# A change to a kernel

A Trainium2 kernel in raw Bass. Each change is traced through the code before it is run; then its result is given, and at the end why.

## The inputs

From the reference program:

~~~python
D_MODEL = 1024
BATCH = 1
SEQ = 256
DEPTH = 2
HEAD_DIM = 64
ROPE_THETA = 10000.0
GM_HEADS = D_MODEL // 2 // HEAD_DIM
GM_CHUNK = 128
NSA_HEADS = D_MODEL // 2 // HEAD_DIM
NSA_KV = NSA_HEADS // 4
NSA_HPG = NSA_HEADS // NSA_KV
CMP_LEN = 32
CMP_STRIDE = 16
SEL_BLOCK = 64
SEL_TOPN = 8
WINDOW = 512
Q_BLOCK = 128
POOL_WIDTH = D_MODEL // 2
POOL_WINDOWS = (2, 4, 8, 16)
POOL_GROUP = POOL_WIDTH // len(POOL_WINDOWS)
S5_WIDTH = D_MODEL // 2
S5_GROUP_CH = 16
S5_GROUPS = S5_WIDTH // S5_GROUP_CH
S5_STATE = 64
FFN_DIM = ((8 * D_MODEL // 3 + 255) // 256) * 256
N_EVEN = (DEPTH + 1) // 2
N_ODD = DEPTH // 2
GM_W = GM_HEADS * HEAD_DIM
NSA_W = NSA_HEADS * HEAD_DIM
KV_W = NSA_KV * HEAD_DIM
EVEN_SPLITS = (GM_W, GM_W, NSA_W, KV_W, KV_W, KV_W, KV_W, KV_W, KV_W, 3 * NSA_HEADS)
EVEN_IN = sum(EVEN_SPLITS)
EVEN_OUT = GM_W + NSA_W
ODD_IN = POOL_WIDTH + S5_WIDTH
ODD_OUT = POOL_WIDTH + S5_WIDTH
RMS_EPS = 1e-6
LN_EPS = 1e-5
NEG_INF = -1e30
SEL_FORCE = 1e4
def setup_inputs(seed=0):
    out = dict(first_inputs(seed))
    for name, value in second_inputs(seed + 1).items():
        if name != "x":
            out[name + "_2"] = value
    return out
def setup_inputs(seed=0):
    import zlib
    import numpy as np
    out = dict(_drawn_inputs(seed))
    spreads = {}
    factors = {'hgrn_norm_g_2': 21.609, 'swa_sinks_2': 23.381}
    for name, (base, spread) in spreads.items():
        noise = np.random.default_rng([zlib.crc32(name.encode()), seed]).standard_normal(out[name].shape)
        drawn = base * np.exp(spread * noise) if base else spread * noise
        out[name] = __import__('jax').numpy.asarray(drawn.astype(out[name].dtype))
    for name, factor in factors.items():
        out[name] = (out[name] * factor).astype(out[name].dtype)
    return out
~~~

## The kernel

This version passes the check below. Parts that the changes do not touch are left out, as marked.

~~~python
from contextlib import ExitStack, nullcontext
import numpy as np
import concourse.bass as bass
from concourse import mybir
F32 = mybir.dt.float32
ALU = mybir.AluOpType
ACT = mybir.ActivationFunctionType
AX = mybir.AxisListType
P = 128
T = 256
D = 1024
TT = T // P
KD = D // P
GW = 256
# ... lines 15 to 32 left out
        self.sem, self.base = sem, START
    def advance(self, n):
        self.base += n
class Chain:
    def __init__(self, sem):
        self.sem, self.n = sem, START
# ... lines 39 to 53 left out
def signals(c, *names):
    for n in names:
        if n not in c.sig:
            c.sig[n] = Signal(c.stack.enter_context(c.nc.semaphore(n)))
    return [c.sig[n] for n in names]
def ffn_stage(c, w_gate, w_up, w_down, per_expert, experts=1, mix=None, keep=1.0, add=0.5, ahead=()):
    nc, x, hT, ps = c.nc, c.x, c.hT, c.ps
# ... lines 61 to 72 left out
    mixed = [c.work[:, T * (4 + n):T * (5 + n)] for n in range(4)]
# ... lines 74 to 87 left out
    with nc.Block() as block:
# ... lines 89 to 154 left out
        def _(pe):
            def down(s, h, start=False, stop=False):
                for t in range(TT):
                    for n in range(2):
                        last = nc.tensor.matmul(ps[:, 4 + 2 * t + n, :], hidden[2 * s + h][:, P * t:P * t + P],
                                                wd[s][:, h, 512 * n:512 * n + 512], start=start, stop=stop,
                                                skip_group_check=True)
# ... lines 162 to 197 left out
        self.sem, self.base = signal.sem, signal.base
# ... lines 199 to 218 left out
        self.c, self.gain, self.order, self.settled = c, gain, order, []
# ... lines 220 to 380 left out
        link = lambda ins: c.vchain(dve, ins)
# ... lines 382 to 439 left out
    def advance(self):
        pass
# ... lines 442 to 468 left out
def split_ffn_stage(c, norm, next_norm, w_gate, w_up, w_down, keep=1.0, add=0.5, then=None, tables=None, aside=None):
    nc, x, ps = c.nc, c.x, c.ps
# ... lines 471 to 479 left out
    high, low, made, silu_made, hidden_made, hidden_high, hidden_low, summed, added = signals(
# ... lines 481 to 515 left out
    after = Step(G // 2, 0)
    first, second = [(0, 0, 0, 0), (1, 1, 1, 0)], (2, 0, 2, 0)
    with nullcontext(c.block) as block:
# ... lines 519 to 585 left out
        def _(dve):
            def make_low(u, done=None):
                number, half, third, _ = u
                dve.wait_ge(high.sem, number + (hb + 1))
                if done is not None:
                    dve.wait_ge(made.sem, done)
                nc.vector.tensor_tensor(lows[half], raws[third], highs[third].bitcast(F32), ALU.subtract).then_inc(low.sem, 1)
# ... lines 593 to 607 left out
            def hidden_lows(n, odd):
                for h in range(2):
                    dve.wait_ge(hidden_high.sem, n * 2 + (ihb + h + 1))
                    nc.vector.tensor_tensor(c.hidden_low[:, 2 * odd + h, :], hidden[h],
                                            c.hidden_high[:, 2 * odd + h, :].bitcast(F32), ALU.subtract)\
                        .then_inc(hidden_low.sem, 1)
# ... lines 614 to 657 left out
            for t in range(TT):
                for n in range(2):
                    dve.wait_ge(summed.sem, summed.base + 2 * t + n + 1)
                    xn = x[:, t, 512 * n:512 * n + 512]
                    nc.vector.scalar_tensor_tensor(out=xn, in0=ps[:, 4 + t + 2 * n, :], scalar=add, in1=xn, op0=ALU.mult,
                                                   op1=ALU.add).then_inc(added.sem, 1)
# ... lines 664 to 670 left out
        def _(pe):
# ... lines 672 to 697 left out
            def down(u, n, odd, final=False, fresh=False):
# ... lines 699 to 703 left out
                if final:
                    for h in range(2):
                        pe.wait_ge(hidden_low.sem, n * 2 + (ilb + h + 1))
# ... lines 707 to 712 left out
                for h in range(2):
                    pe.wait_ge(hidden_low.sem, n * 2 + (ilb + h + 1))
# ... lines 715 to 749 left out
def three_passes(nc, out, still, moving, first, last):
    for n, (a, b) in enumerate(((0, 0), (0, 1), (1, 0))):
        ins = nc.tensor.matmul(out, still[a], moving[b], start=first and n == 0, stop=last and n == 2,
                               skip_group_check=True)
    return ins
KV, QN, KN, VSN, GLN, VN, UN_, EA, EB, EVEN_UNITS = 0, 1, 3, 4, 5, 6, 8, 10, 12, 14
# ... lines 756 to 758 left out
def even_stage(c, norm, next_norm, units, e, then):
    nc, ps, x, seg = c.nc, c.ps, c.x, c.seg
# ... lines 761 to 765 left out
    made, taken, taken_dve, high, low, added, x_half = signals(
# ... lines 767 to 769 left out
    filled, shifted, hidden, pe_taken, gelued, second, kept, rotated, ready = signals(
        c, "cmp_filled", "cmp_shifted", "cmp_hidden", "cmp_pe_taken", "cmp_gelued", "cmp_second", "cmp_kept",
        "cmp_rotated", "cmp_ready")
    turned, rscaled, roped, swapped = signals(c, "rope_turned", "rope_scaled", "roped", "k_swapped")
    masked, var_made, root_made, normed, mixed, gm_made, gm_high, gm_low = signals(
        c, "gm_masked", "gm_var_made", "gm_root_made", "gm_normed", "gm_mixed", "gm_made", "gm_high", "gm_low")
    scored, read, biased, exped, factored, weighted, probs, probs_taken, attended, att_high, att_low = signals(
# ... lines 777 to 804 left out
    with nullcontext(c.block) as block:
# ... lines 806 to 824 left out
        def _(pe):
# ... lines 826 to 828 left out
            def project(n):
# ... lines 830 to 832 left out
                ws = [m.rearrange("p (k f) -> p k f", f=f) for m in split(n)]
# ... lines 834 to 846 left out
            def out(n, bank, tiles=range(TT)):
# ... lines 848 to 855 left out
                ws = [m.rearrange("p (k f) -> p k f", k=4) for m in split(n)]
                parts = (c.act_high, c.act_low) if n < EB else (c.hidden_high, c.hidden_low)
                for t in tiles:
# ... lines 859 to 864 left out
                    if t == 0:
                        last.then_inc(added.sem, 1)
# ... lines 867 to 887 left out
            def cmp_rotate():
                pe.wait_ge(kept.sem, kept.base + 1)
                nc.tensor.matmul(ps[:, 6, 0:2 * NCMP].rearrange("p (g n) -> p g n", g=2), e.rotation, kf,
                                 start=True, stop=True).then_inc(rotated.sem, 1)
            def rope_turn(n):
                pe.wait_ge(taken.sem, taken.base + QN + n + 1)
                nc.tensor.matmul(ps[:, 2 + n, :], e.rotation, flat(seg[:, 4 + 2 * n:6 + 2 * n, :]), start=True, stop=True)\
                    .then_inc(turned.sem, 1)
            def mix():
# ... lines 897 to 899 left out
                for b in range(2):
# ... lines 901 to 905 left out
                    last.then_inc(mixed.sem, 1)
            def score(n):
# ... lines 908 to 912 left out
                else:
                    pe.wait_ge(read.sem, read.base + n)
# ... lines 915 to 932 left out
            def attend(n):
# ... lines 934 to 937 left out
                for p in range(2):
                    for j in range(2):
                        for l in range(slabs(n)):
                            at = 512 + P * (b - 1) + HD * g
                            still = e.vT[:, g, :] if b == 0 else c.vtm[:, l, at:at + HD]
                            last = nc.tensor.matmul(
# ... lines 944 to 946 left out
                                skip_group_check=True)
# ... lines 948 to 986 left out
        def _(act):
# ... lines 988 to 1034 left out
            def att_split(g):
                act.wait_ge(attended.sem, attended.base + 6 * g + 6)
                nc.scalar.activation(c.hidden_high[:, 2 * g:2 * g + 2, :], one(6 + g), ACT.Copy).then_inc(att_high.sem, 1)
# ... lines 1038 to 1070 left out
        def _(dve):
            link = lambda ins: c.vchain(dve, ins)
            def make_low(n):
                w = slice(0, width(n))
                dve.wait_ge(high.sem, high.base + n + 1)
                if n >= 2:
                    dve.wait_ge(made.sem, made.base + n - 1)
                nc.vector.tensor_tensor(lows[n % 2][:, w], raws[n % 3][:, w], highs[n % 3][:, w].bitcast(F32), ALU.subtract)\
                    .then_inc(low.sem, 1)
            def add_x(n, bank):
                half = n % 2
                if n >= EB:
                    dve.wait_ge(taken_dve.sem, taken_dve.base + n - EB + 1)
                for t in range(TT):
                    if t == 0:
                        dve.wait_ge(added.sem, added.base + n - EA + 1)
                    else:
                        dve.wait_ge(made.sem, made.base + n + 1)
                    xg = x[:, t, 512 * half:512 * half + 512]
                    last = nc.vector.tensor_tensor(xg, xg, ps[:, bank + t, :], ALU.add)
                    if t == 0 and n >= EB:
                        last.then_inc(x_half.sem, 1)
                last.then_inc(taken_dve.sem, 1)
            def rope_add(n):
                dve.wait_ge(turned.sem, turned.base + n + 1)
# ... lines 1096 to 1106 left out
            def cmp_rope():
                dve.wait_ge(rotated.sem, rotated.base + 1)
# ... lines 1109 to 1129 left out
            def gm_gate(b):
                dve.wait_ge(mixed.sem, mixed.base + b + 1)
# ... lines 1132 to 1135 left out
            def gm_split(i):
                dve.wait_ge(gm_high.sem, gm_high.base + i + 1)
                pair = slice(2 * i, 2 * i + 2)
                nc.vector.tensor_tensor(c.act_low[:, pair, :], gm[:, pair, :], c.act_high[:, pair, :].bitcast(F32),
                                        ALU.subtract).then_inc(gm_low.sem, 1)
            def bias(n):
# ... lines 1142 to 1148 left out
                nc.vector.tensor_tensor(S[n % 3][:, :, 0:nk], src, mask, ALU.add).then_inc(read.sem, 1)
                dve.wait_ge(read.sem, read.base + n + 1)
# ... lines 1151 to 1162 left out
            def att_split(g):
                dve.wait_ge(att_high.sem, att_high.base + g + 1)
                pair = slice(2 * g, 2 * g + 2)
# ... lines 1166 to 1267 left out
def even_mixer(c, norm, next_norm):
    d = c.dram
    wide = [d["l_even_units"][n] for n in range(EVEN_UNITS - 1)]
# ... lines 1271 to 1273 left out
NT = 16
CH = 32
class StateTables:
# ... lines 1277 to 1294 left out
    def vector(self):
# ... lines 1296 to 1305 left out
        link = lambda ins: c.vchain(self.dve, ins)
# ... lines 1307 to 1372 left out
        wide = lambda s: s.unsqueeze(2).to_broadcast([P, NT, CH])
# ... lines 1374 to 1380 left out
        link(V.scalar_tensor_tensor(out=readout[:, 2, :], in0=readout[:, 1, :], scalar=-1.0, in1=readout[:, 2, :],
                                    op0=ALU.mult, op1=ALU.subtract))
# ... lines 1383 to 1395 left out
        while n < T:
            wide = lambda s: s.unsqueeze(2).to_broadcast([P, NT, n])
            tmp = c.work[:, 2 * D:2 * D + NT * n].rearrange("p (a k) -> p a k", a=NT)
            new = slice(n, 2 * n)
            mul(pr[:, :, new], pr[:, :, 0:n], wide(cs))
            if n >= 64:
                yield
            mul(tmp, pi_[:, :, 0:n], wide(sn))
# ... lines 1404 to 1408 left out
            mul(pi_[:, :, new], pi_[:, :, 0:n], wide(cs))
            if n >= 32:
                yield
            mul(tmp, pr[:, :, 0:n], wide(sn))
# ... lines 1413 to 1423 left out
            link(V.tensor_scalar(sn, t1, 2.0, None, ALU.mult))
    def advance(self):
        if self.stages == 2:
            self.reduced.advance(1)
# ... lines 1428 to 1435 stand in the diff
    assert c.ahead and c.split_ahead
    raws, highs, lows = ([c.raw[r] for r in c.raw_order], [c.weight_high[:, s, :] for s in c.high_order],
                         [c.weight_low[:, s, :] for s in c.low_order])
    loaded = signals(c, *("weights_loaded%d" % r for r in c.raw_order))
    made, taken, taken_dve, high, low, x_half = signals(
        c, "product_made", "product_taken", "product_taken_dve", "weight_high_made", "weight_low_dve", "x_half_final")
    next_norm.x_at = lambda t, q, half=x_half, rows=taken_dve, at=(x_half.base, taken_dve.base): (
# ... lines 1443 to 1450 stand in the diff
    two = lambda s: s.rearrange("p (r t) -> p r t", r=2)
    flat = lambda m: m.rearrange("p a n -> p (a n)")
    u = flat(c.vtm)[:, 0:1024].rearrange("p (m t) -> p m t", m=4)
    y = flat(c.vtm)[:, 1024:2048].rearrange("p (m t) -> p m t", m=4)
# ... lines 1455 to 1461 left out
    turned = [c.rowbuf[:, b, :].rearrange("p (e r t) -> p e r t", e=2, r=2) for b in range(2)]
    wide = lambda s, n: phases[s][:, n, :].unsqueeze(1).to_broadcast([P, 2, T])
    one = lambda bank: ps[:, bank, :].rearrange("p (a t) -> p a t", a=2)
    quarter = lambda bank, m: ps[:, bank + m // 2, T * (m % 2):T * (m % 2) + T]
    read_of = lambda m: quarter(4, m)
    pair = lambda m, n: m[:, 2 * n:2 * n + 2, :]
    with nullcontext(c.block) as block:
# ... lines 1469 to 1475 left out
        def _(pe):
# ... lines 1477 to 1479 left out
            def project(n):
                if n >= 2:
                    pe.wait_ge(taken.sem, taken.base + n - 1)
                ws = [m.rearrange("p (k f) -> p k f", f=GW) for m in split(n)]
                for k in range(KD):
                    parts = [m[:, k, :] for m in (c.act_high, c.act_low)]
                    if n == 0:
                        pe.wait_ge(norm.low.sem, norm.low.base + k + 1)
                    for a in range(2):
                        part = slice(P * a, P * a + P)
                        if n >= ZN:
                            still, moving = [m[:, part] for m in parts], [m[:, k, :] for m in ws]
                        else:
                            still, moving = [m[:, k, part] for m in ws], parts
                        last = three_passes(nc, one(n % 2)[:, a, :], still, moving, k == 0 and a == 0, k == KD - 1)
                last.then_inc(made.sem, 1)
            def glu(n, bank):
                if n == GATE:
                    pe.wait_ge(rotated.sem, rotated.base + NT)
# ... lines 1499 to 1511 stand in the diff
                if n == AN:
                    pe.wait_ge(pool_taken.sem, pool_taken.base + 2)
                elif n == BN:
                    pe.wait_ge(taken_dve.sem, taken_dve.base + 2)
                elif n == BN + 1:
                    pe.wait_ge(taken.sem, taken.base + 5)
# ... lines 1518 to 1533 stand in the diff
                if n in (0, 8):
                    pe.wait_ge(taken.sem, taken.base + n // 8 + 1)
                if n >= 2:
                    pe.wait_ge(rotated.sem, rotated.base + n - 1)
                at = slice(CH * (n % 4), CH * (n % 4) + CH)
                for r in range(2):
                    last = nc.tensor.matmul(ps[:, 2 + n % 2, T * r:T * r + T], b_in[at, r, n // 4, :], u[at, n // 4, :],
                                            start=True, stop=True)
                last.then_inc(driven.sem, 1)
            def readout_of(n):
                pe.wait_ge(unrotated.sem, unrotated.base + n + 1)
                cols = slice(CH * n, CH * n + CH)
                e = turned[n % 2]
                for k, (m, v) in enumerate(((0, e[:, 0, 0]), (1, e[:, 1, 1]), (2, e[:, 0, 1]), (2, e[:, 1, 0]))):
                    last = nc.tensor.matmul(read_of(n // 4)[CH * (n % 4):CH * (n % 4) + CH, :], readout[:, m, cols], v,
                                            start=(k == 0), stop=(k == 3))
                last.then_inc(read.sem, 1)
            def pool_sums():
# ... lines 1552 to 1559 stand in the diff
                for i in range(4):
                    pe.wait_ge(pool_taken.sem, pool_taken.base + i // 2 + 1)
                    last = nc.tensor.matmul(quarter(0, i), weights[:, i, :], buf[:, i, :], start=True, stop=True)
                    if i % 2:
                        last.then_inc(mixed.sem, 1)
# ... lines 1565 to 1568 left out
            for n in range(NT):
                unit = INSERTED.get(n)
                if unit is not None and unit < AN:
                    project(unit)
                elif unit is not None:
                    out(unit, 6 if unit == AN else 0)
                if n == POOLED:
                    pool_sums()
                if n == MIXED:
                    pool_mix()
                if n + 2 < NT:
                    drive(n + 2)
                readout_of(n)
            glu(GATE, 2)
            glu(VALUE, 6)
            out(BN, 0)
            out(BN + 1, 2)
        @block.scalar
        def _(act):
# ... lines 1588 to 1596 left out
            def pool_take(i):
                act.wait_ge(pooled.sem, pooled.base + i + 1)
                nc.scalar.activation(pair(buf, i), one(6 + i), ACT.Copy).then_inc(pool_taken.sem, 1)
            def pool_split(i):
                act.wait_ge(mixed.sem, mixed.base + i // 2 + 1)
                if i == 2:
                    act.wait_ge(mixed.sem, mixed.base + 2)
                nc.scalar.activation(c.act_high[:, i, :], quarter(0, i), ACT.Copy, scale=scale[:, i:i + 1])\
                    .then_inc(pool_high.sem, 1)
            def gelu(i):
                act.wait_ge(y_made.sem, y_made.base + i + 1)
                c.achain(act, nc.scalar.activation(pair(y, i), pair(y, i), ACT.Gelu_apprx_tanh))
                nc.scalar.activation(pair(c.hidden_high, i), pair(y, i), ACT.Copy).then_inc(y_high.sem, 1)
            def glu_split(i):
                act.wait_ge(glu_made.sem, glu_made.base + i + 1)
                nc.scalar.activation(c.act_high[:, 4 + 2 * i:6 + 2 * i, :], pair(g, i), ACT.Copy).then_inc(glu_high.sem, 1)
# ... lines 1613 to 1624 left out
            make_high(GATE)
            make_high(VALUE)
            gelu(1)
            make_high(BN)
            act.wait_ge(made.sem, made.base + GATE + 1)
# ... lines 1630 to 1633 left out
            make_high(BN + 1)
            first_root(c)
            for n in range(2):
                act.wait_ge(made.sem, made.base + BN + n)
                ahead.scalar(act, n)
        @block.vector
        def _(dve):
            link = lambda ins: c.vchain(dve, ins)
            def make_low(n):
                dve.wait_ge(high.sem, high.base + n + 1)
                if n >= 2:
                    dve.wait_ge(made.sem, made.base + n - 1)
                nc.vector.tensor_tensor(lows[n % 2], raws[n % 3], highs[n % 3].bitcast(F32), ALU.subtract).then_inc(low.sem, 1)
            def add_x(n, bank):
                for t in range(TT):
                    if t == 0:
                        dve.wait_ge(added.sem, added.base + (n - AN if n < GATE else n - BN + 2) + 1)
                    else:
                        dve.wait_ge(made.sem, made.base + n + 1)
                    half = n % 2
                    xg = x[:, t, 512 * half:512 * half + 512]
                    last = nc.vector.tensor_tensor(xg, xg, ps[:, bank + t, :], ALU.add)
                    if t == 0 and n >= BN:
                        last.then_inc(x_half.sem, 1)
                last.then_inc(taken_dve.sem, 1)
            def rotate_and_scan(n):
                b = n % 2
                dve.wait_ge(driven.sem, driven.base + n + 1)
                bu = two(ps[:, 2 + b, :])
                nc.vector.tensor_tensor(cosw[b], bu, wide(0, n), ALU.mult)
                nc.vector.tensor_tensor(sinw[b], bu, wide(1, n), ALU.mult).then_inc(rotated.sem, 1)
                dve.wait_ge(rotated.sem, rotated.base + n + 1)
                nc.vector.tensor_tensor(cosw[b][:, 0], cosw[b][:, 0], sinw[b][:, 1], ALU.add)
                link(nc.vector.tensor_tensor(cosw[b][:, 1], cosw[b][:, 1], sinw[b][:, 0], ALU.subtract))
                if n >= 2:
                    dve.wait_ge(unrotated.sem, unrotated.base + n - 1)
# ... lines 1670 to 1676 stand in the diff
                    last = nc.vector.scalar_tensor_tensor(out=y[:, m, :], in0=u[:, m, :], scalar=skip[:, m:m + 1],
                                                          in1=read_of(m), op0=ALU.mult, op1=ALU.add)
                last.then_inc(y_made.sem, 1)
            def y_split(i):
                dve.wait_ge(y_high.sem, y_high.base + i + 1)
                nc.vector.tensor_tensor(pair(c.hidden_low, i), pair(y, i), pair(c.hidden_high, i).bitcast(F32),
                                        ALU.subtract).then_inc(y_low.sem, 1)
            def pool_split(i):
                dve.wait_ge(pool_high.sem, pool_high.base + 2 * (i // 2) + 2)
                nc.vector.scalar_tensor_tensor(out=c.act_low[:, i, :], in0=quarter(0, i), scalar=scale[:, i:i + 1],
                                               in1=c.act_high[:, i, :].bitcast(F32), op0=ALU.mult, op1=ALU.subtract)\
# ... lines 1688 to 1694 stand in the diff
                nc.vector.tensor_tensor(c.act_low[:, 4 + 2 * i:6 + 2 * i, :], pair(g, i),
                                        c.act_high[:, 4 + 2 * i:6 + 2 * i, :].bitcast(F32), ALU.subtract).then_inc(glu_low.sem, 1)
            if tables_ready is not None:
                dve.wait_ge(*tables_ready)
            norm.vector(dve)
            make_low(1)
            for n in range(NT):
                rotate_and_scan(n)
                if n in (0, 3, 6, 9):
                    make_low(2 + n // 3)
                if n == 11:
                    make_y(0)
                    for i in range(4):
# ... lines 1708 to 1720 stand in the diff
            for i in range(2):
                glu_split(i)
            make_low(BN + 1)
            add_x(BN, 0)
            dve.wait_ge(made.sem, made.base + ODD_UNITS - 1)
            ahead.vector(dve, high.base + ODD_UNITS + 1)
# ... lines 1727 to 1733 stand in the diff
                    pool.wait_ge(read.sem, read.base + n - 1)
                for e in range(2):
                    last = nc.gpsimd.tensor_tensor(turned[b][:, e], w[b], wide(e, n), ALU.mult)
                last.then_inc(unrotated.sem, 1)
    for n, s in enumerate(loaded):
# ... lines 1739 to 1748 stand in the diff
        s.advance(2)
class OddTables:
    def __init__(self, c):
        t, seg = c.tables, c.seg
        flat = lambda m: m.rearrange("p a b -> p (a b)")
        self.operators = t[:, 0:2048].rearrange("p (g t s) -> p g t s", g=4, t=TT)
        self.weights = t[:, 2048:2560].rearrange("p (g d) -> p g d", g=4)
        self.scale, self.skip = t[:, 2560:2564], t[:, 2564:2568]
        self.lam = [t[:, 2568 + NT * n:2568 + NT * n + NT] for n in range(3)]
        self.b_in = t[:, 2616:3640].rearrange("p (r m s) -> p r m s", r=2, m=4)
        self.c_out = [t[:, 3640 + 512 * n:4152 + 512 * n].rearrange("p (n c) -> p n c", n=NT) for n in range(2)]
        self.decay = t[:, 4664:4664 + NT]
        self.phases = [flat(m).rearrange("p (n t) -> p n t", n=NT) for m in (seg[:, 0:16], seg[:, 16:32])]
        self.readout = flat(c.merged[:, 0:6]).rearrange("p (m n) -> p m n", m=3)
def odd_mixer(c, norm, next_norm):
    d, o = c.dram, OddTables(c)
    odd_stage(c, norm, next_norm, [d["l_odd_units"][n] for n in range(ODD_UNITS)], o.operators, o.weights,
# ... lines 1766 to 1778 left out
def weight_unit(d, layer, u):
    w, outs = d["l_w_in"][46 * layer:46 * layer + 46], d["l_outs"][16 * layer:16 * layer + 16]
    for first, end, at in ((RQ, HF, 0), (HF, HQ, 16), (HQ, HI, 12), (HI, RG, 20), (RG, GA, 8), (HGATE, SQ, 24),
                           (SQ, GB, 28), (GC, SO, 42)):
        if first <= u < end:
            return w[at + u - first]
# ... lines 1785 to 1788 left out
    for first, gate, out in ((GA, 34, 0), (GB, 38, 4)):
        if first <= u < first + 8:
            i = (u - first) // 2
            return outs[out + i] if (u - first) % 2 else w[gate + i]
def out_unit(u):
    for branch, first in enumerate((GA, GB)):
# ... lines 1795 to 1797 left out
def mixer_stage(c, norm, next_norm, layer, decay, rotation, cos, sin, causal, reset, mask, sinks, raw_bounds, bound, rest, norm_gain, then):
    nc, ps, d, seg = c.nc, c.ps, c.dram, c.seg
    tables_ready, c.tables_loaded = c.tables_loaded, None
    first_layer = layer == 0
    order = c.raw_order[0:2]
    assert sorted(order) == [0, 1]
    loaded = signals(c, *("weights_loaded%d" % r for r in order))
    made, taken, taken_dve, high, low, added = signals(
        c, "product_made", "product_taken", "product_taken_dve", "weight_high_made", "weight_low_dve", "merged_added")
    turned, rscaled, roped = signals(c, "rope_turned", "rope_scaled", "roped")
# ... lines 1808 to 1812 left out
    hg_scored, hg_turned, masked, driven, drive_taken, stated, hg_made, hg_kept, hg_scaled, hg_back = signals(
# ... lines 1814 to 1817 left out
    sw_scored, read, biased, sw_exped, factored, weighted, probs, probs_taken, attended, output = signals(
# ... lines 1819 to 1873 left out
    with nullcontext(c.block) as block:
# ... lines 1875 to 1887 left out
        def _(pe):
# ... lines 1889 to 1922 left out
            def rope_turn(k):
                wait_taken(pe, k)
                nc.tensor.matmul(ps[:, 2 + k, :], rotation, flat(seg[:, 2 * k:2 * k + 2, :]),
                                 start=True, stop=True).then_inc(turned.sem, 1)
# ... lines 1927 to 1963 left out
            def hg_drives(h):
# ... lines 1965 to 1973 left out
                last.then_inc(driven.sem, 1)
            def hg_output(h):
# ... lines 1976 to 1982 left out
                for n in range(1, NB):
                    rows, to = L * (n % 4), P * (n // 4)
                    last = nc.tensor.matmul(ps[rows:rows + L, 7, to:to + P], q[h // 4][:, h % 4, L * n:L * n + L],
                                            state[h % 2][:, n - 1, :], start=False, stop=(n == NB - 1),
                                            skip_group_check=True)
# ... lines 1988 to 1996 left out
            def sw_score(n):
# ... lines 1998 to 2001 left out
                else:
                    pe.wait_ge(read.sem, read.base + n)
# ... lines 2004 to 2062 left out
        def _(act):
# ... lines 2064 to 2068 left out
            def unload(u):
# ... lines 2070 to 2106 left out
                elif u < GC:
# ... lines 2108 to 2110 left out
                    else:
                        act.wait_ge(added.sem, added.base + i - 1)
                    half_tanh(gate[2 + i % 2])
                else:
# ... lines 2115 to 2117 left out
                    else:
                        act.wait_ge(added.sem, added.base + i + 1)
# ... lines 2120 to 2160 left out
            def hg_take_turned(h):
                act.wait_ge(masked.sem, masked.base + h + 1)
                if h >= 2:
                    act.wait_ge(driven.sem, driven.base + h - 1)
                nc.scalar.activation(kt[h % 2], two(ps[:, 6, T:2 * T]), ACT.Copy).then_inc(hg_turned.sem, 1)
            def hg_take_drive(h):
                act.wait_ge(driven.sem, driven.base + h + 1)
# ... lines 2168 to 2210 left out
            def merged_split(i):
                act.wait_ge(added.sem, added.base + 5 + i)
# ... lines 2213 to 2269 left out
        def _(dve):
            link = lambda ins: c.vchain(dve, ins)
            def make_low(u):
                dve.wait_ge(high.sem, high.base + u + 1)
                if u >= 2:
                    dve.wait_ge(made.sem, made.base + u - 1)
                nc.vector.tensor_tensor(weight_low[u % 2], raws[u % 2], weight_high[u % 3].bitcast(F32),
                                        ALU.subtract).then_inc(low.sem, 1)
# ... lines 2278 to 2284 left out
            def unload(u):
# ... lines 2286 to 2298 left out
                pair = c.merged[:, 2 * i:2 * i + 2, :]
# ... lines 2300 to 2304 left out
                else:
# ... lines 2306 to 2308 left out
                    nc.vector.tensor_tensor(pair, pair, weight, ALU.add).then_inc(added.sem, 1)
            def rope_add(k):
                dve.wait_ge(turned.sem, turned.base + k + 1)
# ... lines 2312 to 2396 left out
            def sw_bias(n):
# ... lines 2398 to 2403 left out
                nc.vector.tensor_tensor(S[n % 3][:, :, 0:nk], src, mask[:, n % 2, 0:nk].unsqueeze(1).to_broadcast([P, 4, nk]),
                                        ALU.add).then_inc(read.sem, 1)
                dve.wait_ge(read.sem, read.base + n + 1)
# ... lines 2407 to 2530 left out
class Choice:
    def __init__(self, c):
        w = c.work
        pair = lambda o: w[:, o:o + 16].rearrange("p (t e) -> p t e", t=TT)
# ... lines 2535 to 2539 left out
    nc, ps, x, small, E = c.nc, c.ps, c.x, c.small, EXPERTS
# ... lines 2541 to 2620 left out
    link = lambda ins: c.vchain(dve, ins)
# ... lines 2622 to 2626 left out
        link(V.scalar_tensor_tensor(out=r.weight[:, t], in0=choice.one[:, t], scalar=s(4)[:, t:t + 1], in1=choice.tmp[:, t],
                                    op0=ALU.mult, op1=ALU.add))
# ... lines 2629 to 2635 left out
    nc, ps = c.nc, c.ps
# ... lines 2637 to 2659 left out
class MoeUnits:
# ... lines 2661 to 2692 left out
    def make_low(self, dve, u):
        raw = self.c.slots[u % 6]
        for h in range(2):
            dve.wait_ge(self.high.sem, self.high.base + 2 * u + h + 1)
            high, low = self.half(u, h)
            self.c.nc.vector.tensor_tensor(low, raw[:, HALF * h:HALF * h + HALF], high.bitcast(F32), ALU.subtract)\
                .then_inc(self.low.sem, 1)
def experts_stage(c, r, iota, units, keep, choice):
    nc, ps, x, E = c.nc, c.ps, c.x, EXPERTS
# ... lines 2702 to 2705 left out
     y_high, y_low, combined, x_parts) = signals(
# ... lines 2707 to 2718 left out
    with nc.Block() as block:
# ... lines 2720 to 2726 left out
        def _(pe):
            mm = nc.tensor.matmul
            def gather(p, piece, bank):
                part, quarter = piece // 4, piece % 4
# ... lines 2731 to 2785 left out
            def up(n):
                if n:
                    pe.wait_ge(hidden_low.sem, hidden_low.base + n)
                for j in range(2):
                    across(units.up(n, j), 4 * j, n // PER, 1)
            def turn(n):
# ... lines 2792 to 2794 left out
                last.then_inc(turned.sem, 1)
            def down(n):
                e, m = n // PER, n % PER
                pe.wait_ge(hidden_low.sem, hidden_low.base + n + 1)
                if m == 0 and e:
                    pe.wait_ge(y_low.sem, y_low.base + 2 * e)
# ... lines 2801 to 2810 left out
            def combine(e):
                pe.wait_ge(given_taken.sem, given_taken.base + e + 1)
                for q in range(2):
                    pe.wait_ge(y_low.sem, y_low.base + 2 * e + q + 1)
                    for t in range(TT):
                        for n, y in enumerate((c.y_high, c.y_low)):
                            last = mm(ps[:, 4 + 2 * t + q, :], c.given[:, e % 2, P * t:P * t + P],
                                      y[:, 512 * q:512 * q + 512], start=(e == 0 and n == 0), stop=(e == E - 1 and n == 1),
                                      skip_group_check=True)
# ... lines 2820 to 2837 left out
        def _(act):
            def take_gathered(p, quarter, bank):
                act.wait_ge(gathered.sem, gathered.base + 8 * p + quarter + 1)
# ... lines 2841 to 2851 left out
            def make_hidden_high(n):
                act.wait_ge(turned.sem, turned.base + n + 1)
                nc.scalar.activation(c.slot_high, columns(1), ACT.Copy).then_inc(hidden_high.sem, 1)
            def take_outputs(e):
                act.wait_ge(used.sem, used.base + 2 * units.down(PER * e + PER - 1, 1) + 2)
                for q in range(2):
                    nc.scalar.activation(c.y_high[:, 512 * q:512 * q + 512], ps[:, 2 + q, :], ACT.Copy, scale=weight_of(e))\
                        .then_inc(y_high.sem, 1)
# ... lines 2860 to 2891 left out
        def _(dve):
# ... lines 2893 to 2897 left out
            def take_gathered(p, quarter, bank):
                dve.wait_ge(gathered.sem, gathered.base + 8 * p + quarter + 5)
                nc.vector.tensor_copy(pairs[p % 2][1][:, 2 * quarter:2 * quarter + 2, :], pair_columns(bank))\
                    .then_inc(taken_low.sem, 1)
            def make_hidden(n):
                dve.wait_ge(silu_made.sem, silu_made.base + n + 1)
                dve.wait_ge(used.sem, up_done(n))
                if n:
                    dve.wait_ge(turned.sem, turned.base + n)
                nc.vector.tensor_tensor(hidden, silu, ps[:, 1, :], ALU.mult).then_inc(hidden_made.sem, 1)
            def make_hidden_low(n):
                dve.wait_ge(hidden_high.sem, hidden_high.base + n + 1)
                nc.vector.tensor_tensor(c.slot_low, columns(1), c.slot_high.bitcast(F32), ALU.subtract)\
                    .then_inc(hidden_low.sem, 1)
            def split_outputs(e):
                for q in range(2):
                    dve.wait_ge(y_high.sem, y_high.base + 2 * e + q + 1)
                    at = slice(512 * q, 512 * q + 512)
                    nc.vector.scalar_tensor_tensor(out=c.y_low[:, at], in0=ps[:, 2 + q, :], scalar=weight_of(e),
                                                   in1=c.y_high[:, at].bitcast(F32), op0=ALU.mult, op1=ALU.subtract)\
                        .then_inc(y_low.sem, 1)
# ... lines 2919 to 3050 left out
def end_stage(c):
    nc, x, small = c.nc, c.x, c.small
    summed, rooted, gains, added, stored = signals(c, "stat_ready", "root_ready", "gains_loaded", "x_added", "stored")
    out = c.dram["out"].rearrange("o (t p) d -> p (o t) d", p=P)
    with nc.Block() as block:
        @block.sync
        def _(sp):
            for t in range(TT):
                for h in range(2):
                    sp.wait_ge(added.sem, added.base + 2 * t + h + 1)
# ... lines 3061 to 3068 left out
        def _(dve):
# ... lines 3070 to 3077 left out
            for t in range(TT):
                dve.wait_ge(rooted.sem, rooted.base + t + 1)
                link(nc.vector.reciprocal(small[:, 6 + t:7 + t], small[:, 2 + t:3 + t]))
                for h in range(2):
# ... lines 3082 to 3085 left out
                    nc.vector.scalar_tensor_tensor(out=xh, in0=xh, scalar=small[:, 6 + t:7 + t], in1=c.rowbuf[:, 1, half],
                                                   op0=ALU.mult, op1=ALU.add).then_inc(added.sem, 1)
# ... lines 3088 to 3090 left out
    added.advance(4)
    stored.advance(64)
SIGNALS = ("stat_ready stat_biased x_half_final root_ready normed packed unloaded gains_loaded "
# ... lines 3094 to 3097 left out
           "cmp_gelued cmp_second cmp_rotated pooled pooled_taken pool_mixed s5_angle_reduced s5_sines s5_driven "
           "s5_rotated s5_scanned s5_unrotated s5_read s5_skipped ret_scored ret_decayed ret_summed ret_kept "
           "ret_squared ret_square_summed ret_rooted ret_scaled ret_gated hg_sigmoid hg_bounded hg_logged "
           "hg_summed hg_exped hg_queries hg_keys hg_scored hg_turned_taken hg_masked hg_driven hg_drive_taken "
           "hg_stated hg_made hg_kept hg_back_turned hg_rooted hg_scaled bound_diff_made "
           "logits_made logit_diff_made logit_exp_made mix_spread chosen_made placed moe_picked moe_gathered "
           "moe_taken moe_loaded0 moe_loaded1 moe_loaded2 moe_loaded3 moe_loaded4 moe_loaded5 moe_unit_high "
           "moe_unit_low_dve moe_parts_used moe_silu_made moe_hidden_made moe_hidden_turned moe_hidden_high "
           "moe_hidden_low moe_combined input_high input_low weight_high_made weight_low_dve s_silu_made s_gate_summed s_up_summed "
# ... lines 3107 to 3113 stand in the diff
    def sb(name, *shape):
        c.bytes = c.bytes + int(np.prod(shape)) * 4
        return c.stack.enter_context(nc.sbuf_tensor(name, [P, *shape], F32))[...]
    c.bytes, c.ahead, c.split_ahead = 0, False, False
# ... lines 3118 to 3136 left out
    part = lambda n, *shape: c.stack.enter_context(nc.sbuf_tensor(n, [P, *shape], mybir.dt.float32r))[...]
    c.act = part("act_parts", KD, 2, T)
    c.act_high, c.act_low = c.act[:, :, 0, :], c.act[:, :, 1, :]
    c.weight_high, c.weight_low = part("weight_high", 3, KD * GW), part("weight_low", 2, KD * GW)
    c.ps = c.stack.enter_context(nc.psum_tensor("ps", [P, 8, 512], F32))[...]
def enter_phase(c, phase):
# ... lines 3143 to 3155 left out
    if phase == "dense":
        c.hidden_high, c.hidden_low = tensor("hidden_high", F32R, 4, T), tensor("hidden_low", F32R, 4, T)
# ... lines 3158 to 3163 left out
    c.y_high, c.y_low = tensor("y_high", F32R, D), tensor("y_low", F32R, D)
# ... lines 3165 to 3347 left out
~~~

## The check

Each version is built for the chip and then run in the instruction-level simulator with its race detector on. The run must end, and the outputs must be finite and agree with the reference within bounds. A version can fail by a data race, a semaphore race, a deadlock, NaN or inf, wrong values, a read of memory that it has not written, or a refusal by the build. The simulator fills memory that was never written with NaN and refuses most reads of bytes that still belong to an earlier tile. The race detector takes semaphore waits and drains, with what follows from them, as order. Queue order serves between TensorE's matmuls and transposes, except in the row-tile case below; on another engine it does not order a compute instruction's write after an earlier compute instruction's read, whatever the distance. It also counts as data races, when nothing orders them, two engines on one PSUM bank and 32-partition quadrant, reads included; two matmuls from different row tiles of one tiling mode into one bank and quadrant; and two Pool instructions in which different Q7 cores both read or both write the same 16 partitions, the cores being counted from each operand's start partition. A wait on an engine's compute instruction covers its earlier compute instructions. Most reads of SBUF or PSUM bytes last written under another tensor's name are refused, padding included.

## Change 1, to the kernel above

~~~diff
--- before.py
+++ after.py
@@ -1428,8 +1428,8 @@
             self.sines.advance(1)
 UN, ZN, AN, BN = 0, 2, 4, 8
 GATE, VALUE, ODD_UNITS = 6, 7, 10
-INSERTED = {0: 1, 3: 2, 6: 3, 11: 4, 13: 5}
-POOLED, MIXED = 8, 9
+INSERTED = {0: 1, 3: 2, 6: 3, 11: 4, 15: 5}
+POOLED, MIXED, BY_DVE = 8, 9, 14
 def odd_stage(c, norm, next_norm, units, operators, weights, scale, b_in, decay, phases, readout, skip, then):
     nc, ps, x = c.nc, c.ps, c.x
     tables_ready, c.tables_loaded = c.tables_loaded, None
@@ -1443,8 +1443,9 @@
         (rows.sem, at[1] + 3 + q) if t else (half.sem, at[0] + q + 1))
     driven, rotated, scanned, unrotated, read, y_made, y_high, y_low = signals(
         c, "s5_driven", "s5_rotated", "s5_scanned", "s5_unrotated", "s5_read", "s5_skipped", "s5_high", "s5_low")
-    pooled, pool_taken, mixed, pool_high, pool_low, glu_made, glu_high, glu_low, added = signals(
-        c, "pooled", "pooled_taken", "pool_mixed", "pool_high", "pool_low", "glu_made", "glu_high", "glu_low", "x_added")
+    pooled, pool_taken, mixed, pool_high, pool_low, glu_made, glu_high, glu_low, added, valued = signals(
+        c, "pooled", "pooled_taken", "pool_mixed", "pool_high", "pool_low", "glu_made", "glu_high", "glu_low", "x_added",
+        "glu_valued")
     used = {r: (ODD_UNITS + 2 - n) // 3 for n, r in enumerate(c.raw_order)}
     c.raw_order, c.high_order, c.low_order = (rotate(o, ODD_UNITS) for o in (c.raw_order, c.high_order, c.low_order))
     ahead = Ahead(c, then, used)
@@ -1499,13 +1500,16 @@
                 else:
                     pe.wait_ge(taken_dve.sem, taken_dve.base + 1)
                 ws = [m.rearrange("p (k f) -> p k f", k=4) for m in split(n)]
-                for k in range(4):
-                    if n == GATE and k % 2 == 0:
-                        pe.wait_ge(y_low.sem, y_low.base + k // 2 + 1)
-                    for m in range(4):
-                        last = three_passes(nc, quarter(bank, m), [v[:, k, P * m:P * m + P] for v in ws],
-                                            [v[:, k, :] for v in (c.hidden_high, c.hidden_low)],
-                                            k == 0 and m % 2 == 0, k == 3)
+                for pair in (((0, 1, 2, 3),) if n == GATE else ((0, 1), (2, 3))):
+                    for k in range(4):
+                        if n == GATE and k % 2 == 0:
+                            pe.wait_ge(y_low.sem, y_low.base + k // 2 + 1)
+                        for m in pair:
+                            last = three_passes(nc, quarter(bank, m), [v[:, k, P * m:P * m + P] for v in ws],
+                                                [v[:, k, :] for v in (c.hidden_high, c.hidden_low)],
+                                                k == 0 and m % 2 == 0, k == 3)
+                    if pair == (0, 1):
+                        last.then_inc(valued.sem, 1)
                 last.then_inc(made.sem, 1)
             def out(n, bank):
                 first = 0 if n < GATE else 4
@@ -1518,16 +1522,18 @@
                 else:
                     pe.wait_ge(pool_low.sem, pool_low.base + 4)
                 ws = [m.rearrange("p (k f) -> p k f", k=4) for m in split(n)]
-                for t in range(TT):
-                    for k in range(4):
-                        if n == AN and t == 0:
-                            pe.wait_ge(pool_low.sem, pool_low.base + k + 1)
-                        if n == BN and t == 0 and k % 2 == 0:
-                            pe.wait_ge(glu_low.sem, glu_low.base + k // 2 + 1)
-                        last = three_passes(nc, ps[:, bank + t, :],
-                                            [v[:, first + k, P * t:P * t + P] for v in (c.act_high, c.act_low)],
-                                            [v[:, k, :] for v in ws], k == 0, k == 3)
-                    if t == 0:
+                order = [(t, k) for t in range(TT) for k in range(4)]
+                if n == BN:
+                    order = [(t, 2 * i + j) for i in range(2) for t in range(TT) for j in range(2)]
+                for t, k in order:
+                    if n == AN and t == 0:
+                        pe.wait_ge(pool_low.sem, pool_low.base + k + 1)
+                    if n == BN and t == 0 and k % 2 == 0:
+                        pe.wait_ge(glu_low.sem, glu_low.base + k // 2 + 1)
+                    last = three_passes(nc, ps[:, bank + t, :],
+                                        [v[:, first + k, P * t:P * t + P] for v in (c.act_high, c.act_low)],
+                                        [v[:, k, :] for v in ws], k == 0, k == 3)
+                    if t == 0 and k == 3:
                         last.then_inc(added.sem, 1)
                 last.then_inc(made.sem, 1)
             def drive(n):
@@ -1552,8 +1558,8 @@
                 pe.wait_ge(taken.sem, taken.base + 4)
                 for i in range(4):
                     for t in range(TT):
-                        last = nc.tensor.matmul(quarter(6, i), z[:, t, P * i:P * i + P], operators[:, i, t, :],
-                                                start=(t == 0), stop=(t == TT - 1))
+                        last = nc.tensor.matmul(quarter(6, i)[:, P * t:T], z[:, t, P * i:P * i + P], operators[:, i, t, P * t:T],
+                                                start=(t == 0), stop=(t == TT - 1), skip_group_check=True)
                     if i % 2:
                         last.then_inc(pooled.sem, 1)
             def pool_mix():
@@ -1670,7 +1676,14 @@
                 rate = decay[:, n:n + 1].to_broadcast([P, T])
                 for r in range(2):
                     last = nc.vector.tensor_tensor_scan(w[b][:, r], rate, cosw[b][:, r], 0.0, ALU.mult, ALU.add)
-                last.then_inc(scanned.sem, 1)
+                if n < BY_DVE:
+                    last.then_inc(scanned.sem, 1)
+                    return
+                link(last)
+                dve.wait_ge(read.sem, read.base + n - 1)
+                for e in range(2):
+                    last = nc.vector.tensor_tensor(turned[b][:, e], w[b], wide(e, n), ALU.mult)
+                last.then_inc(unrotated.sem, 1)
             def make_y(i):
                 dve.wait_ge(read.sem, read.base + 8 * i + 8)
                 for m in (2 * i, 2 * i + 1):
@@ -1688,7 +1701,7 @@
                     .then_inc(pool_low.sem, 1)
             def glu_product(i):
                 dve.wait_ge(taken.sem, taken.base + 5)
-                dve.wait_ge(made.sem, made.base + VALUE + 1)
+                dve.wait_ge(*((made.sem, made.base + VALUE + 1) if i else (valued.sem, valued.base + 1)))
                 nc.vector.tensor_tensor(pair(g, i), one(6 + i), pair(gate, i), ALU.mult).then_inc(glu_made.sem, 1)
             def glu_split(i):
                 dve.wait_ge(glu_high.sem, glu_high.base + i + 1)
@@ -1708,13 +1721,12 @@
                         pool_split(i)
                 if n == 13:
                     y_split(0)
-                    add_x(AN, 6)
                     make_low(GATE)
-                if n == 15:
-                    add_x(AN + 1, 0)
-                    make_low(VALUE)
             make_y(1)
+            add_x(AN, 6)
             y_split(1)
+            make_low(VALUE)
+            add_x(AN + 1, 0)
             make_low(BN)
             for i in range(2):
                 glu_product(i)
@@ -1727,7 +1739,7 @@
             add_x(BN + 1, 2)
         @block.gpsimd
         def _(pool):
-            for n in range(NT):
+            for n in range(BY_DVE):
                 b = n % 2
                 pool.wait_ge(scanned.sem, scanned.base + n + 1)
                 if n >= 2:
@@ -1739,10 +1751,12 @@
         s.advance(16 * ((ODD_UNITS + 2 - n) // 3))
     for s in (made, high, low):
         s.advance(ODD_UNITS)
-    for s in (driven, rotated, scanned, unrotated, read):
+    for s in (driven, rotated, unrotated, read):
         s.advance(NT)
+    scanned.advance(BY_DVE)
     taken.advance(5)
     x_half.advance(2)
+    valued.advance(1)
     for s in (taken_dve, pool_high, pool_low, added):
         s.advance(4)
     for s in (y_made, y_high, y_low, pooled, pool_taken, mixed, glu_made, glu_high, glu_low):
@@ -3107,7 +3121,7 @@
            "s_hidden_made s_hidden_high s_hidden_low s_summed product_taken_dve merged_added hg_gated cat_high "
            "cat_low merged_high merged_low weights_loaded2 unit_made x_added rows_scaled cmp_filled cmp_shifted "
            "cmp_kept cmp_ready k_swapped gm_masked gm_made gm_high gm_low s5_high s5_low "
-           "pool_high pool_low glu_made glu_high glu_low moe_x_high moe_taken_low moe_given moe_given_taken "
+           "pool_high pool_low glu_made glu_valued glu_high glu_low moe_x_high moe_taken_low moe_given moe_given_taken "
            "moe_output_high moe_output_low ").split()
 def allocate(c):
     nc = c.nc
~~~

### Trace

1. The diff, hunk by hunk.
 - `INSERTED` moves unit 5 (AN+1) from n=13 to n=15, and `BY_DVE = 14` is new.
 - The signal `valued` ("glu_valued") is made, advanced by 1 and listed in `SIGNALS`.
 - `glu`: VALUE runs quarter pairs (0,1) then (2,3) over banks 6 and 7 and increments `valued` after the first pair.
 - `out`: BN's order becomes halves of k over both t, banks 0 and 1. `added` comes at t=0, k=3.
 - `pool_sums`: the t=1 matmul covers columns 128:256 only.
 - `rotate_and_scan`: for n>=14 DVE itself writes `turned[b]` and increments `unrotated`, and `scanned` is not incremented.
 - `glu_product(0)` waits on `valued`.
 - DVE order: the two `add_x` calls and `make_low(VALUE)` move past the loop.
 - Pool loops over `range(BY_DVE)`, and `scanned` advances 14.

2. `glu`, VALUE, bank 6. Pair (0,1) writes `quarter(6,0)` and `quarter(6,1)`, both in bank 6. The start flag is set at k=0, m=0, first pass. Pair (2,3) uses bank 7, with start at m=2. The increment of `valued` hangs on k=3, m=1, pass 2, which is the last write to bank 6. Does DVE then read bank 6 while PE writes it? `glu_product(0)` reads `one(6)` only, and PE is in bank 7 by then. `glu_product(1)` waits for `made` at VALUE+1. For GATE the tuple is (0,1,2,3), so `valued` is incremented once per stage, and `valued.advance(1)` agrees.

3. `out`, BN. The order is (0,0),(0,1),(1,0),(1,1),(0,2),(0,3),(1,2),(1,3). The waits on `glu_low` come at (0,0) for 1 and at (0,2) for 2, so (1,0) and (1,1) are covered by the first and (1,2) and (1,3) by the second. Two groups are open at once, but in banks 0 and 1. The Trainium skill's PSUM page limits a start's clearing to its own 2 KiB bank, so neither loses its partial sum. At t=0, k=3 bank 0 is complete, and `added` is incremented once. This closes.

4. `pool_sums`. For t=0 the output is 256 columns with start; for t=1 it is columns 128:256 of the same quarter, with moving data `operators[:, i, 1, 128:256]`, also 128 wide. Columns 0:128 lose their t=1 term, which is zero for a causal window if the table is so laid out; the table's filling is left out. A start for an odd i clears the bits of the bank's finished neighbour and no data, so the sums stand.

5. The moved calls, for a cycle. DVE at n=13: `make_low(GATE)` needs `made` 5, that is AN, which PE issues at n=11 before `drive(13)`. PE at n=15 does AN+1, needing `pool_low` 4 (DVE at n=11) and the low of unit 5 (DVE at n=9). Then `readout_of(15)` needs `unrotated` 16, from DVE n=15. `make_y(1)` needs `read` 16. `add_x(AN,6)` needs `made` 5. `y_split(1)` follows `gelu(1)`, and `make_low(VALUE)` needs `made` 6. PE's VALUE needs `taken_dve` 1, BN needs `taken_dve` 2, and both come in that order. `make_low(BN)` needs `made` 7, GATE, which needs `y_low` 2, issued earlier on DVE. No cycle shows in the printed lines. ACT's lines 1613 to 1624 are left out.

6. `turned` written by DVE at n=14, b=0. Its earlier reader is `readout_of(12)`, and `dve.wait_ge(read.sem, read.base + n - 1)` is 13, so readouts 0 to 12 are finished. Pool's write of `turned[0]` at n=12 lies before that readout. For n=15 the value is 14, covering readout 13. `w[b]` is read after `link(last)`, which is a DVE wait on the scan. The operands are SBUF, legal for VectorE. Data placement is sound so far as the waits mean what their numbers say.

7. Does each number on `unrotated` still name one event? Two engines now increment it: Pool for n=0..13 and DVE for n=14, 15. The reader is PE's `pe.wait_ge(unrotated.sem, unrotated.base + n + 1)`. For n=13 it waits for 14, meant as Pool's fourteenth increment. What holds DVE's first increment after that one?
 - DVE at n=14 waits `driven` 15, from `drive(14)` at PE n=12, before `readout_of(12)`.
 - It waits `unrotated.base + n - 1` = 13, which is Pool n=12.
 - It waits `read` 13, which is readout 12, needing only `unrotated` 13.
 - `link` waits on DVE's own instructions.
 None needs Pool's n=13 products. Pool n=13 starts on `scanned` 14 and `read` 12 and may still be running two 512-element products.

8. Could the work between on DVE order it? After scan 13 come `y_split(0)`, waiting `y_high` 1 (`gelu(0)` on `y_made` 1, from `read` 8), and `make_low(GATE)`, waiting `made` 5 (PE n=11) and `high` 7. ACT's unprinted lines stand before `make_high(GATE)`. To order Pool n=13 they would have to follow an observer of `unrotated` 14; the printed ones are `readout_of(13)` and DVE's own n=15, both unable to precede these. The copy in `make_low(GATE)` costs time, and likely lets Pool finish first, but time is no order.

9. The consequence, followed. With `unrotated` at 13, DVE n=14 can raise it to 14. PE's wait for 14 passes and `readout_of(13)` reads `turned[1]` while Pool n=13 is writing it. DVE at n=15 likewise waits for `unrotated` 14 before scanning into `w[1]`, which Pool n=13 reads; DVE's own increment satisfies that wait. The same wait can thus be met by either engine's increment. Before the change Pool alone incremented, in its own queue's sequence, so the count was unambiguous.

10. Remaining bookkeeping: `scanned` gets 14 increments and advances 14; `unrotated` gets 14+2 and advances 16. Totals agree, so the fault is in the order of increments alone.

11. Weighing. The arithmetic regrouping, the bank use and the reordered DVE calls close. The open fault is `unrotated`: Pool's increment for n=13 and DVE's for n=14 are unordered, and waits for 14 on PE and DVE can be met by either. The missing order exists on every schedule, even where timing gives right numbers. A data race on `turned[1]` or `w[1]` is its consequence, and the ambiguous wait, which comes before it, should be reported first. The forecast is a semaphore race.

Verdict before the run: it fails with a semaphore race (chance of passing: 8 in 100).

### Result

The version failed with a semaphore race.

~~~text
SemaphoreRace: DVE (I-6704) increments semaphore 151:s5_unrotated from 22 to 23 and is not ordered after PE (I-6190)'s wait for it >= 22, which can be met by Pool (I-6817) (incremented it to 22) and also by this update: on hardware the wait may pass after either.
~~~

## Trying a fix

Step 7 found this. The message's 22 is the count PE's `readout_of(13)` waits for, reached by Pool's n=13 increment, and 23 is DVE's n=14 increment; both fit a base of 8. DVE must observe Pool's fourteenth increment before adding its own.

~~~diff
--- before.py
+++ after.py
@@ -1681,4 +1681,5 @@
                     return
                 link(last)
+                dve.wait_ge(unrotated.sem, unrotated.base + n)
                 dve.wait_ge(read.sem, read.base + n - 1)
                 for e in range(2):
~~~

At n=14 the new wait is met only by Pool's n=13 increment, so both DVE increments follow it and the waits for 14 on PE and DVE name one event. At n=15 it names DVE's own earlier increment. Pool n=13 needs `scanned` 14 and `read` 12, both available without DVE's n=14 products, so no cycle arises. Counts and space stay unchanged. The remaining risk is a second fault from the reordered calls or the left-out ACT lines. Chance of passing: 82 in 100.

The patched version passed the check.

The run confirms that the new wait removes the race and brings no deadlock in the simulator; the patched version was not run on a chip. The patch cures the fault. It gives up the overlap of DVE's n=14 products with Pool's n=13 products, though only the second product carries the increment. The cause's "DVE must observe" is too strong: a separate semaphore for DVE would also do.

## Why change 1 failed

The deciding rule is the check's rule for a wait for at least a count: an increment that the wait did not count, and that could meet it in place of one that it counted, has to be ordered after the wait, or after the increments that it counted. DVE's increment was ordered after neither. Before the change the increments all stood in Pool's own queue, one after another, so a later one could not stand in for an earlier one.

On a chip, harm is possible: the code lets `readout_of(13)` read `turned[1]` before Pool has finished, since the architecture page says engines synchronise only through semaphores. Pool's head start may hide it; not run.

The trace in hindsight. Steps 7 and 8 decided it. Step 8 set aside ACT's left-out lines; the message settles that they give no order. Step 9's further claim, that DVE's own n=15 wait for base+14 can be met by its n=14 increment, follows from the code, but the message does not report it. In the patched version DVE's n=14 increment comes after Pool's n=13 increment, so that wait again stands for Pool's work. One clause of step 8 is false: it calls both printed observers of `unrotated` 14 unable to precede ACT's left-out lines. This holds for DVE's n=15, but `readout_of(13)` needs only Pool's n=13 and what PE issues before it, such as `drive(15)` on `rotated` base+14, and nothing printed makes these depend on `make_low(GATE)`. An ACT wait on that readout could therefore have given the order; the message shows that none did, so the verdict stands. What step 8 calls the copy in `make_low(GATE)` is a subtraction, which changes nothing in the argument.

To carry over. When part of a loop's work moves to another engine that increments the same semaphore, check for every wait on it that each increment the wait does not count, and that could meet it in place of one that it counts, is ordered after that wait, or after the increments that it counts; matching totals do not show this.
